# A change to a kernel

A Trainium2 kernel in Tile. Each change is traced through the code before it is run; then its result is given, and at the end why.

## The inputs

From the reference program:

~~~python
D_MODEL = 1024
BATCH = 1
SEQ = 256
DEPTH = 1
DEC_BATCH = 1
DEC_SEQ = 1024
PAST_LEN = 128
SG_HEADS = 4
SG_WIDTH = D_MODEL // 2
SG_HEAD_DIM = SG_WIDTH // SG_HEADS
SG_CHUNK = 128
GLA_HEADS = 4
GLA_K_WIDTH = D_MODEL // 4
GLA_V_WIDTH = D_MODEL // 2
GLA_DK = GLA_K_WIDTH // GLA_HEADS
GLA_DV = GLA_V_WIDTH // GLA_HEADS
GLA_CHUNK = 64
GLA_GATE_RANK = 16
GLA_GATE_NORMALIZER = 16.0
SPLIT_SIZES = (SG_WIDTH, SG_WIDTH, GLA_K_WIDTH, GLA_K_WIDTH, GLA_V_WIDTH, GLA_V_WIDTH, GLA_GATE_RANK, GLA_GATE_RANK)
SPLIT_IDX = tuple(int(i) for i in np.cumsum(SPLIT_SIZES)[:-1])
IN_COLS = int(sum(SPLIT_SIZES))
D_MIX = SG_WIDTH + GLA_V_WIDTH
D_FF = ((8 * D_MODEL // 3 + 127) // 128) * 128
CONV_WIDTH = 3
N_MOD = 6
EPS = 1e-6
kernel_name = "hymba_style_sg_gla_bidir_encoder"
_first_inputs = setup_inputs
_narrow_inputs = setup_inputs
~~~

The reference program's inputs, by name, type and shape:

~~~text
x_prompt: float32 [1, 256, 1024]
x_sample: float32 [1, 1024, 1024]
c_prompt: float32 [1, 1024]
c_sample: float32 [1, 1024]
w_ada: float32 [1, 1024, 6144]
b_ada: float32 [1, 6144]
g_pre_mix: float32 [1, 1024]
g_post_mix: float32 [1, 1024]
g_pre_ffn: float32 [1, 1024]
g_post_ffn: float32 [1, 1024]
w_in: float32 [1, 1024, 2592]
w_s: float32 [1, 4, 128, 128]
b_s: float32 [1, 4, 128]
g_vn: float32 [1, 512]
g_out_a: float32 [1, 512]
w_gf: float32 [1, 16, 256]
b_gf: float32 [1, 256]
w_gb: float32 [1, 16, 256]
b_gb: float32 [1, 256]
g_out_b: float32 [1, 512]
w_out: float32 [1, 1024, 1024]
w_up: float32 [1, 1024, 5632]
w_conv: float32 [1, 3, 5632]
b_conv: float32 [1, 5632]
w_down: float32 [1, 2816, 1024]
~~~

## The kernel

This version passes the check below.

~~~python
from contextlib import ExitStack
import concourse.bass as bass
import concourse.tile as tile
from concourse import mybir
from concourse.masks import make_identity
from concourse._compat import with_exitstack
F32 = mybir.dt.float32
F32R = mybir.dt.float32r
BF16 = mybir.dt.bfloat16
U8 = mybir.dt.uint8
AF = mybir.ActivationFunctionType
ALU = mybir.AluOpType
PSUM = bass.MemoryType.PSUM
DRAM = bass.MemoryType.DRAM
P = 128
D = 1024
KT = 8
NTOK = 1280
NT = 10
NH = 4
CH = 64
DFF = 2816
NFF = DFF // P
EPS = 1e-6
QKL_BLOCKS = ((0, 256), (256, 512), (768, 512))
@with_exitstack
def encoder_kernel(ctx: ExitStack, tc: tile.TileContext, x_prompt, x_sample, c_prompt, c_sample,
                   w_ada, b_ada, g_pre_mix, g_post_mix, g_pre_ffn, g_post_ffn, w_in, w_s, b_s,
                   g_vn, g_out_a, w_gf, b_gf, w_gb, b_gb, g_out_b, w_out, w_up, w_conv, b_conv,
                   w_down, out_p, out_s):
    nc = tc.nc
    w_ada, w_in, w_out, w_up, w_down = w_ada[0], w_in[0], w_out[0], w_up[0], w_down[0]
    def pool(name, bufs=1, side="left", space=None):
        if space is None:
            cm = tc.tile_pool(name=name, bufs=bufs, side=side, reuse_waits="tile")
        else:
            cm = tc.tile_pool(name=name, bufs=bufs, space=space)
        p = cm.__enter__()
        return p, lambda: cm.__exit__(None, None, None)
    def x_rows(t):
        return x_prompt[0, P * t:P * t + P, :] if t < 2 else x_sample[0, P * (t - 2):P * (t - 1), :]
    def out_rows(t):
        return out_p[0, P * t:P * t + P, :] if t < 2 else out_s[0, P * (t - 2):P * (t - 1), :]
    dram, dram_close = pool("scratch", space=DRAM)
    qk_d = [dram.tile([P, 2, NTOK], F32, name=f"qk_d{i}") for i in range(2)]
    vr_d = [dram.tile([NTOK, 512], F32, name=f"vr_d{i}") for i in range(2)]
    m_d = dram.tile([NTOK, D], F32, name="m_d")
    x1_d = dram.tile([NTOK, D], F32, name="x1_d")
    h2_d = dram.tile([P, KT, 640], F32, name="h2_d")
    cp, cp_close = pool("const")
    wp, wp_close = pool("wp", side="right")
    h1p, h1_close = pool("h1")
    wx, wx_close = pool("wx", side="right")
    gpa, gpa_close = pool("gpa", bufs=2, space=PSUM)
    gpb, gpb_close = pool("gpb", bufs=2, space=PSUM)
    mm, mm_close = pool("mm", bufs=4, space=PSUM)
    wstate = {"i": 0, "wx": wx, "nx": 5}
    gstate = [gpa, gpb]
    def gtile(name, shape=(P, 512)):
        gstate.reverse()
        return gstate[1].tile(list(shape), F32, tag="g", name=name)
    def wslot(name):
        i = wstate["i"]
        wstate["i"] += 1
        if i % (5 + wstate["nx"]) < 5:
            return wp.tile([P, 2, 512], F32R, tag="w", name=name, bufs=5)
        return wstate["wx"].tile([P, 2, 512], F32R, tag="w", name=name, bufs=wstate["nx"])
    def raw_tile(name):
        return wp.tile([P, 512], F32, tag="raw", name=name, bufs=3)
    def split(w, raw, eng=None):
        nc.scalar.activation(w[:, 0, :], raw, AF.Copy)
        (eng or nc.gpsimd).tensor_tensor(out=w[:, 1, :], in0=raw, in1=w[:, 0, :].bitcast(F32), op=ALU.subtract)
    def rstd_of(pl, ssq, n, scale, eps, tag):
        ms = pl.tile([P, n], F32, tag="rm_" + tag, name="ms", bufs=2)
        nc.gpsimd.tensor_scalar(ms, ssq, scale, eps, op0=ALU.mult, op1=ALU.add)
        r = pl.tile([P, n], F32, tag="rr_" + tag, name="rstd", bufs=2)
        nc.gpsimd.tensor_tensor(out=r, in0=ms, in1=mhalf.to_broadcast([P, n]) if n > 1 else mhalf, op=ALU.pow)
        return r
    nc.scalar.preload_act_table_set("natural_log_exp_and_others")
    ident = cp.tile([P, P], F32, name="ident")
    make_identity(nc, ident)
    mhalf = cp.tile([P, 1], F32, name="mhalf")
    nc.vector.memset(mhalf, -0.5)
    zcol = cp.tile([P, 16], F32, name="zcol")
    nc.vector.memset(zcol, 0.0)
    su, su_close = pool("startup", side="right")
    crt = raw_tile("craw")
    craw, craw2 = crt[0:16, 0:P], crt[0:16, P:2 * P]
    nc.sync.dma_start(craw[0:8, :], c_prompt[0].rearrange("(k p) -> k p", p=P))
    nc.sync.dma_start(craw[8:16, :], c_sample[0].rearrange("(k p) -> k p", p=P))
    rows1 = raw_tile("rows1")[0:100, 0:P]
    o = 0
    R1 = {}
    def put(name, ap, n):
        nonlocal o
        nc.scalar.dma_start(rows1[o:o + n, :], ap)
        R1[name] = o
        o += n
    r128 = lambda ap: ap.rearrange("(k p) -> k p", p=P)
    put("g_pre_mix", r128(g_pre_mix[0]), 8)
    put("b_ada", r128(b_ada[0]), 48)
    put("g_pre_ffn", r128(g_pre_ffn[0]), 8)
    put("g_post_mix", r128(g_post_mix[0]), 8)
    put("g_post_ffn", r128(g_post_ffn[0]), 8)
    put("b_s", b_s[0], 4)
    put("g_out_a", r128(g_out_a[0]), 4)
    put("g_out_b", r128(g_out_b[0]), 4)
    R1["bg"] = o
    nc.scalar.dma_start(rows1[o:o + 4, 0:64], b_gf[0].rearrange("(h d) -> h d", d=64))
    nc.scalar.dma_start(rows1[o:o + 4, 64:128], b_gb[0].rearrange("(h d) -> h d", d=64))
    o += 4
    n1 = o
    c1 = cp.tile([P, n1], F32, name="c1")
    cs = cp.tile([P, KT, 32], F32, name="cs")
    nc.vector.memset(cs, 0.0)
    csil = craw2
    nc.scalar.activation(csil, craw, AF.Exp, scale=-1.0)
    nc.vector.tensor_scalar(csil, csil, 1.0, None, op0=ALU.add)
    nc.vector.reciprocal(csil, csil)
    nc.vector.tensor_tensor(out=csil, in0=csil, in1=craw, op=ALU.mult)
    pt = gtile("pt_c")
    nc.tensor.transpose(pt[:, 0:16], csil, ident[0:16, 0:16])
    for s in range(2):
        nc.vector.tensor_copy(cs[:, :, s], pt[:, 8 * s:8 * s + 8])
    pt = gtile("pt_r1")
    nc.tensor.transpose(pt[:, 0:n1], rows1[0:n1, :], ident[0:n1, 0:n1])
    nc.vector.tensor_copy(c1, pt[:, 0:n1])
    def col(name, n):
        return c1[:, R1[name]:R1[name] + n]
    def bc2(ap, n):
        return ap.unsqueeze(2).to_broadcast([P, n, 2])
    def mod_finish(G, ps):
        mrow = raw_tile(f"mrow{G}")
        nc.scalar.activation(mrow, ps, AF.Copy)
        pt = gtile(f"pt_mod{G}", (P, 4, P))
        for j in range(4):
            nc.tensor.transpose(pt[:, j, :], mrow[:, P * j:P * j + P], ident)
        m = cp.tile([P, 16, 2], F32, name=f"modT{G}")
        nc.vector.tensor_tensor(
            out=m.rearrange("p (g j) s -> p g j s", g=4),
            in0=pt.rearrange("p j (g r) -> p g j r", g=4)[:, :, :, 0:2],
            in1=c1[:, R1["b_ada"] + 16 * G:R1["b_ada"] + 16 * G + 16].rearrange("p (g j) -> p g j", g=4)
            .unsqueeze(3).to_broadcast([P, 4, 4, 2]), op=ALU.add)
        return m
    xts = {}
    def load_x(t):
        xts[t] = su.tile([P, D], F32, tag="x", name=f"x{t}", bufs=3)
        nc.sync.dma_start(xts[t], x_rows(t))
    def prep_x(t):
        xt = xts[t]
        sq = raw_tile(f"sq{t}").bitcast(BF16)
        ssq = su.tile([P, 1], F32, tag="ssq", name=f"ssq{t}", bufs=3)
        nc.scalar.activation(sq, xt, AF.Square, accum_out=ssq)
        r = rstd_of(su, ssq, 1, 1.0 / D, EPS, "x")
        nc.vector.tensor_scalar(xt, xt, r, None, op0=ALU.mult)
    def transpose_x(t):
        xt = xts[t]
        for hf in range(2):
            pt = gtile(f"pt_x{t}_{hf}", (P, 4, P))
            for j in range(4):
                kt = 4 * hf + j
                nc.tensor.transpose(pt[:, j, :], xt[:, P * kt:P * kt + P], ident)
            c0 = P * t if t < 2 else P * ((t - 2) % 4)
            dst = xrs[t][:, 4 * hf:4 * hf + 4, c0:c0 + P]
            if hf:
                nc.scalar.activation(dst, pt, AF.Copy)
            else:
                nc.vector.tensor_copy(dst, pt)
    hh = h1p.tile([P, KT, NTOK], F32R, name="h1hi")
    hl = h1p.tile([P, KT, NTOK], F32R, name="h1lo")
    AB = cp.tile([P, KT, 2, 2], F32, name="AB")
    def prep_h1(t0, n, kt):
        s = 0 if t0 == 0 else 1
        xs = xrs[t0 // P][:, kt, 0:n]
        nc.vector.tensor_scalar(xs, xs, AB[:, kt, 1, s:s + 1], AB[:, kt, 0, s:s + 1], op0=ALU.mult, op1=ALU.add)
        hs = hh[:, kt, t0:t0 + n]
        nc.scalar.activation(hs, xs, AF.Copy)
        nc.vector.tensor_tensor(out=hl[:, kt, t0:t0 + n], in0=xs, in1=hs.bitcast(F32), op=ALU.subtract)
    def new_xr(t0):
        x = su.tile([P, KT, 512], F32, tag="xr", name=f"xr{t0}", bufs=1)
        xrs.update({t: x for t in range(t0, t0 + 4)})
    xrs = {t: x for x in [su.tile([P, KT, 256], F32, name="xr0")] for t in (0, 1)}
    new_xr(2)
    was, wqk = {}, {}
    for t in range(2, 5):
        load_x(t)
    rawl = raw_tile("rawl")[:, 0:256].rearrange("p (k c) -> p k c", k=KT)
    nc.sync.dma_start(rawl, w_in[:, 2560:2592].rearrange("(k p) c -> p k c", p=P))
    def load_kt(kt):
        was[kt] = su.tile([P, KT, 2, P], F32, tag="wa", name=f"wa{kt}", bufs=3)
        for c in range(2):
            nc.sync.dma_start(was[kt][:, :, c, :],
                              w_ada[:, D * c + P * kt:D * c + P * kt + P].rearrange("(k p) c -> p k c", p=P))
        raw = raw_tile(f"raw_qk{kt}")
        nc.sync.dma_start(raw, w_in[P * kt:P * kt + P, 1024:1536])
        wqk[kt] = wslot(f"wqk{kt}")
        split(wqk[kt], raw)
    mrows = {}
    def mod_mm(kt):
        ps = gpa.tile([P, 512], F32, tag="g", name=f"ps_mod0_{kt}")
        for k in range(KT):
            g = k % 4
            nc.tensor.matmul(ps[32 * g:32 * g + 32, 0:256], cs[:, k, :], was[kt][:, k].rearrange("p a c -> p (a c)"),
                             start=(k < 4), stop=(k >= 4))
        mrow = mrows[kt] = raw_tile(f"mrow0_{kt}")[:, 0:256]
        nc.scalar.activation(mrow, ps[:, 0:256], AF.Copy)
    def mod_tr(kt):
        mrow = mrows[kt]
        pt = gpa.tile([P, 512], F32, tag="g", name=f"pt_mod0_{kt}")
        for c in range(2):
            nc.tensor.transpose(pt[:, P * c:P * c + P], mrow[:, P * c:P * c + P], ident)
        ab = AB[:, kt]
        nc.vector.tensor_reduce(out=ab, in_=pt[:, 0:256].rearrange("p (c g r) -> p c r g", c=2, g=4)[:, :, 0:2, :],
                                op=ALU.add, axis=mybir.AxisListType.X)
        bcol = c1[:, R1["b_ada"] + kt:R1["b_ada"] + kt + 9:8]
        nc.vector.tensor_tensor(out=ab, in0=ab, in1=bcol.unsqueeze(2).to_broadcast([P, 2, 2]), op=ALU.add)
        gcol = c1[:, R1["g_pre_mix"] + kt:R1["g_pre_mix"] + kt + 1]
        nc.vector.tensor_scalar(ab[:, 1, :], ab[:, 1, :], 1.0, gcol, op0=ALU.add, op1=ALU.mult)
    wl = []
    for kh in range(2):
        w = wslot(f"wl{kh}")
        src = rawl[:, 4 * kh:4 * kh + 4, :].unsqueeze(2).to_broadcast([P, 4, 4, 32])
        v = lambda i: w[:, i, :].rearrange("p (k r c) -> p k r c", k=4, r=4)
        nc.scalar.activation(v(0), src, AF.Copy)
        nc.vector.tensor_tensor(out=v(1), in0=src, in1=v(0).bitcast(F32), op=ALU.subtract)
        wl.append(w)
    load_kt(0)
    for t in range(2, 5):
        prep_x(t)
    load_x(5)
    load_kt(1)
    prep_x(5)
    transpose_x(2)
    mod_mm(0)
    transpose_x(3)
    mod_tr(0)
    for t in range(4, 6):
        transpose_x(t)
    sg, sg_close = pool("sg")
    L = sg.tile([P, NTOK], F32R, name="L")
    def mm3(ps, pairs, mids):
        n = len(pairs)
        for i, (st, mv) in enumerate(pairs):
            for f in mids.get(i, ()):
                f()
            nc.tensor.matmul(ps, st, mv, start=(i == 0), stop=(i == n - 1))
    def qk_step(acc, kt):
        for t0, n, ct, ps in acc:
            if ct == 0:
                st = [wl[kt // 4][:, i, P * (kt % 4):P * (kt % 4) + P] for i in range(2)]
            else:
                st = [wqk[kt][:, i, P * (ct - 1):P * ct] for i in range(2)]
            for i, (w, h) in enumerate(((0, hh), (0, hl), (1, hh))):
                nc.tensor.matmul(ps, st[w], h[:, kt, t0:t0 + n], start=(kt == 0 and i == 0),
                                 stop=(kt == KT - 1 and i == 2), skip_group_check=True)
    def qk_done(acc):
        for t0, n, ct, ps in acc:
            if ct == 0:
                nc.scalar.activation(L[0:96, t0:t0 + n], ps[0:96], AF.Copy)
                nc.vector.tensor_tensor(out=L[32:64, t0:t0 + n], in0=ps[32:64],
                                        in1=L[32:64, t0:t0 + n].bitcast(F32), op=ALU.subtract)
            else:
                isq = ct < 3
                ev = sg.tile([P, 512], F32, tag="ev", name=f"ev{t0}_{ct}", bufs=2)
                nc.scalar.activation(ev[:, 0:n], ps, AF.Copy, scale=0.125 if isq else 1.0)
                nc.sync.dma_start(qk_d[(ct - 1) % 2][:, 0 if isq else 1, t0:t0 + n], ev[:, 0:n])
    def mtile(name):
        return mm.tile([P, 512], F32, tag="mm", name=name)
    acc = [(256, 512, ct, mtile(f"ps_qkS0_{ct}") if ct < 4 else gpb.tile([P, 512], F32, tag="g", name="ps_qkS0_4"))
           for ct in range(5)]
    for kt in range(KT):
        if kt + 2 < KT:
            load_kt(kt + 2)
        prep_h1(256, 512, kt)
        if kt + 1 < KT:
            mod_mm(kt + 1)
        qk_step(acc[:3], kt)
        if kt + 1 < KT:
            mod_tr(kt + 1)
        qk_step(acc[3:], kt)
        if kt in (1, 2):
            load_x(kt - 1)
        if kt in (3, 4):
            prep_x(kt - 3)
        if kt in (4, 5):
            transpose_x(kt - 4)
        if kt > 4:
            load_x(kt + 1)
    for kt in range(KT):
        prep_h1(0, 256, kt)
    qk_done(acc)
    new_xr(6)
    for t in range(6, 9):
        prep_x(t)
    load_x(9)
    prep_x(9)
    acc = [(0, 256, ct, (mtile(f"ps_qkP_{ct}") if ct < 4 else gpb.tile([P, 512], F32, tag="g", name="ps_qkP_4"))[:, 0:256])
           for ct in range(5)]
    for kt in range(KT):
        qk_step(acc, kt)
        if kt % 2 == 1:
            transpose_x(6 + kt // 2)
    for kt in range(KT):
        prep_h1(768, 512, kt)
    qk_done(acc)
    su_close()
    mo, mo_close = pool("mod", side="right")
    wgr = raw_tile("wgr")[0:96, :].rearrange("p (h c) -> p h c", h=NH)
    wg = sg.tile([96, NH, P], F32R, name="wg")
    nc.vector.memset(wgr, 0.0)
    for r in range(3):
        nc.scalar.dma_start(wgr[32 * r:32 * r + 16, :, 0:64], w_gf[0].rearrange("r (h d) -> r h d", d=64))
        nc.scalar.dma_start(wgr[32 * r + 16:32 * r + 32, :, 64:128], w_gb[0].rearrange("r (h d) -> r h d", d=64))
    nc.vector.tensor_copy(wg, wgr)
    nc.vector.tensor_tensor(out=wg[64:96], in0=wgr[64:96], in1=wg[64:96].bitcast(F32), op=ALU.subtract)
    gvn = sg.tile([P, 512], F32, name="gvn")
    nc.scalar.dma_start(gvn, g_vn.to_broadcast([P, 512]))
    wsr = raw_tile("wsr").rearrange("p (h c) -> p h c", h=NH)
    nc.scalar.dma_start(wsr, w_s[0].rearrange("h i j -> i h j"))
    wsT = sg.tile([P, NH, P], F32, name="wsT")
    mods, mwa = {}, {}
    msteps = [(G, k) for G in (1, 2) for k in range(KT)]
    def mod_load(i):
        G, k = msteps[i]
        mwa[i] = mo.tile([P, 2048], F32, tag="wa", name=f"wa{G}_{k}", bufs=3)
        nc.sync.dma_start(mwa[i], w_ada[P * k:P * k + P, 2048 * G:2048 * G + 2048])
    def mod_step(i):
        G, k = msteps[i]
        if k == 0:
            mods[G] = mtile(f"ps_mod{G}")
        w = mwa.pop(i)
        for g in range(4):
            nc.tensor.matmul(mods[G][32 * g:32 * g + 32, :], cs[:, k, :], w[:, 512 * g:512 * g + 512],
                             start=(k == 0), stop=(k == KT - 1))
        if i + 3 < len(msteps):
            mod_load(i + 3)
        if k == KT - 1:
            mods[G] = mod_finish(G, mods[G])
    for i in range(3):
        mod_load(i)
    mi = 0
    acc = [(768, 512, ct, mtile(f"ps_qkS1_{ct}") if ct < 3 else gpb.tile([P, 512], F32, tag="g", name=f"ps_qkS1_{ct}"))
           for ct in range(5)]
    for kt in range(KT):
        qk_step(acc, kt)
        if kt in (2, 4, 6):
            mod_step(mi)
            mi += 1
    qk_done(acc)
    pt = gtile("pt_ws", (P, NH, P))
    for h in range(NH):
        nc.tensor.transpose(pt[:, h, :], wsr[:, h, :], ident)
    nc.vector.tensor_copy(wsT, pt)
    def load_one(name, kt, ca, cb):
        raw = raw_tile(f"raw_{name}{kt}")
        nc.sync.dma_start(raw[:, 0:256], w_in[P * kt:P * kt + P, ca:ca + 256])
        nc.sync.dma_start(raw[:, 256:512], w_in[P * kt:P * kt + P, cb:cb + 256])
        w = wslot(f"w_{name}{kt}")
        split(w, raw, nc.vector if name == "a0" or kt % 2 else None)
        return w
    def group_mm(t, ws, name, mids):
        ps = mm.tile([P, 512], F32, tag="mm", name=f"ps_{name}{t}")
        ops = []
        for kt in range(KT):
            a, b = hh[:, kt, P * t:P * t + P], hl[:, kt, P * t:P * t + P]
            ops += [(a, ws[kt][:, 0, :]), (a, ws[kt][:, 1, :]), (b, ws[kt][:, 0, :])]
        mm3(ps, ops, mids)
        return ps
    def group_a(p, t, ws, mids):
        ps = group_mm(t, ws, f"ga{p}_", mids)
        vr = sg.tile([P, 512], F32, tag="ev", name=f"vr{p}_{t}", bufs=2)
        e = sg.tile([P, 256], F32, tag="er", name=f"er{p}_{t}", bufs=2)
        nc.scalar.activation(e, ps[:, 256:512], AF.Exp, scale=-1.0)
        nc.scalar.activation(vr[:, 0:256], ps[:, 0:256], AF.Copy)
        nc.scalar.activation(e, e, AF.Ln, bias=1.0)
        nc.scalar.activation(e, e, AF.Exp, scale=-1.0)
        nc.vector.tensor_tensor(out=vr[:, 256:512], in0=ps[:, 256:512], in1=e, op=ALU.mult)
        nc.sync.dma_start(vr_d[p][P * t:P * t + P, :], vr)
    sgs = {}
    def group_b(p, t, ws, mids):
        ps = group_mm(t, ws, f"gb{p}_", mids)
        pv = ps.rearrange("p (a h c) -> p a h c", a=2, h=2)
        st = sg.tile([P, 2, 6], F32, tag="bst", name="bst", bufs=2)
        mv = sg.tile([P, 2, 2], F32, tag="mv", name="mv", bufs=2)
        for i in range(2):
            nc.vector.bn_stats(st[:, i, :], pv[:, 1, i, :])
        for i in range(2):
            nc.vector.bn_aggr(mv[:, i, :], st[:, i, :])
        ua = sg.tile([P, 2, 2, P], F32, tag="ev", name="ua", bufs=2)
        u = ua[:, 0]
        nc.scalar.activation(u, pv[:, 0], AF.Copy)
        r = rstd_of(sg, mv[:, :, 1], 2, 1.0, EPS, "v")
        vn = sg.tile([P, 2, P], F32, tag="er", name="vn", bufs=2)
        for i in range(2):
            nc.vector.tensor_scalar(vn[:, i, :], pv[:, 1, i, :], mv[:, i, 0:1], r[:, i:i + 1],
                                    op0=ALU.subtract, op1=ALU.mult)
        sgs[(p, t)] = (ua, vn)
    def sg_mix(p, t):
        ua, vn = sgs.pop((p, t))
        u, a = ua[:, 0], ua[:, 1]
        mx = gtile(f"mx{p}_{t}")
        for i in range(2):
            nc.tensor.matmul(mx[:, P * i:P * i + P], wsT[:, 2 * p + i, :], vn[:, i, :], start=True, stop=True)
        nc.vector.tensor_tensor(out=a, in0=mx[:, 0:256].rearrange("p (h c) -> p h c", h=2),
                                in1=gvn[:, 256 * p:256 * p + 256].rearrange("p (h c) -> p h c", h=2), op=ALU.mult)
        ssq = sg.tile([P, 2], F32, tag="assq", name="assq", bufs=2)
        for i in range(2):
            bs = R1["b_s"] + 2 * p + i
            nc.vector.scalar_tensor_tensor(out=a[:, i, :], in0=a[:, i, :], scalar=c1[:, bs:bs + 1], in1=u[:, i, :],
                                           op0=ALU.add, op1=ALU.mult)
            nc.scalar.activation(vn[:, i, :], a[:, i, :], AF.Square, accum_out=ssq[:, i:i + 1])
        r = rstd_of(sg, ssq, 2, 1.0 / P, EPS, "a")
        for i in range(2):
            nc.gpsimd.tensor_scalar(a[:, i, :], a[:, i, :], r[:, i:i + 1], 0.0, op0=ALU.mult, op1=ALU.add)
        nc.sync.dma_start(m_d[P * t:P * t + P, 256 * p:256 * p + 256], a.rearrange("p h c -> p (h c)"))
    ga = wo = pm = None
    RING = 6
    def gla_setup():
        nonlocal smask, mask, T, scT, St, bdqs, klp
        smask = ga.tile([P, 256], F32, name="smask")
        nc.vector.memset(smask, 1.0)
        sm3 = smask.rearrange("p (c t) -> p c t", t=CH)
        nc.vector.memset(sm3[0:64, :, 0:1], 0.0)
        nc.vector.memset(sm3[64:128, :, CH - 1:CH], 0.0)
        mf = ga.tile([P, P], F32, name="mf")
        nc.gpsimd.memset(mf, 1.0)
        for half in range(2):
            rows = mf[64 * half:64 * half + 64]
            nc.gpsimd.affine_select(out=rows[:, 0:64], in_=rows[:, 0:64], compare_op=ALU.is_ge, fill=0.0,
                                    base=0, pattern=[[1, 64]], channel_multiplier=-1)
            nc.gpsimd.affine_select(out=rows[:, 64:128], in_=rows[:, 64:128], compare_op=ALU.is_ge, fill=0.0,
                                    base=0, pattern=[[-1, 64]], channel_multiplier=1)
        mask = ga.tile([P, P], U8, name="mask")
        nc.vector.tensor_copy(mask, mf)
        T = ga.tile([P, 2, P], F32, name="T")
        nc.gpsimd.memset(T, 0.0)
        scT = [ga.tile([P, 2, P], F32, name=f"scT{i}") for i in range(RING)]
        St = ga.tile([P, 4 * RING, P], F32, name="St")
        bdqs = [ga.tile([P, 4, P], F32, name=f"bdq{i}") for i in range(2)]
        klp = ga.tile([P, 4, P], F32, name="klp")
        for z in scT + bdqs + [klp]:
            nc.gpsimd.memset(z, 0.0)
    smask = mask = T = scT = St = bdqs = klp = None
    hst, pst, qds = {}, {}, {}
    def s0(n):
        h, i = n // 5, (n % 5 + 1) % 5
        p, hr = h // 2, 64 * (h % 2)
        t0 = 256 * i
        if n % 5 == 0:
            hst[h] = ga.tile([P, 20], F32, tag="dec", name=f"dec{h}", bufs=2)
        dec = hst[h]
        qd = qds[n] = ga.tile([P, 256], F32, tag="qd", name=f"qd{h}_{i}", bufs=8)
        qk = ga.tile([P, 2, 256], F32, tag="qk", name=f"qk{h}_{i}", bufs=2)
        for d in range(2):
            nc.sync.dma_start(qk[64 * d:64 * d + 64], qk_d[p][hr:hr + 64, :, t0:t0 + 256])
        z = gtile(f"z{h}_{i}")
        z = z[:, 0:256]
        nc.tensor.matmul(z, wg[:, h, :], L[0:96, t0:t0 + 256], start=True, stop=True)
        bg = c1[:, R1["bg"] + h:R1["bg"] + h + 1]
        az = ga.tile([P, 256], F32, tag="az", name="az", bufs=1)
        nc.scalar.activation(az, z, AF.Abs, bias=bg)
        g = ga.tile([P, 256], F32, tag="gg", name="gg", bufs=1)
        nc.vector.tensor_scalar(g, z, bg, 0.0, op0=ALU.add, op1=ALU.min)
        nc.scalar.activation(az, az, AF.Exp, scale=-1.0)
        nc.scalar.activation(az, az, AF.Ln, bias=1.0)
        nc.gpsimd.tensor_tensor(out=g, in0=g, in1=az, op=ALU.subtract)
        b = ga.tile([P, 256], F32, tag="b", name="b", bufs=1)
        nc.vector.tensor_tensor_scan(b[0:64], smask[0:64], g[0:64], 0.0, op0=ALU.mult, op1=ALU.add)
        nc.vector.tensor_tensor_scan(b[64:128, ::-1], smask[64:128, ::-1], g[64:128, ::-1], 0.0,
                                     op0=ALU.mult, op1=ALU.add)
        b3 = b.rearrange("p (c t) -> p c t", t=CH)
        g3 = g.rearrange("p (c t) -> p c t", t=CH)
        bl = ga.tile([P, 4], F32, tag="bl", name="bl", bufs=2)
        for d in range(2):
            rs = slice(64 * d, 64 * d + 64)
            nc.vector.tensor_copy(bl[rs], b3[rs, :, CH - 1] if d == 0 else b3[rs, :, 0])
        kd = ga.tile([P, 256], F32, tag="kd", name="kd", bufs=2)
        nc.scalar.activation(kd, b, AF.Exp, scale=-1.0 / 16)
        eb = ga.tile([P, 256], F32, tag="az", name="eb", bufs=1)
        nc.scalar.activation(eb, b, AF.Exp, scale=1.0 / 16)
        nc.vector.tensor_tensor(out=g3, in0=bl.unsqueeze(2).to_broadcast([P, 4, CH]), in1=b3, op=ALU.subtract)
        nc.scalar.activation(dec[:, 4 * i:4 * i + 4], bl, AF.Exp, scale=1.0 / 16)
        nc.gpsimd.tensor_tensor(out=kd, in0=qk[:, 1, :], in1=kd, op=ALU.mult)
        nc.gpsimd.tensor_tensor(out=qd, in0=qk[:, 0, :], in1=eb, op=ALU.mult)
        kl = ga.tile([P, 256], F32, tag="kl", name="kl", bufs=2)
        nc.scalar.activation(kl, g, AF.Exp, scale=1.0 / 16)
        nc.gpsimd.tensor_tensor(out=kl, in0=qk[:, 1, :], in1=kl, op=ALU.mult)
        qd3 = qd.rearrange("p (c t) -> p c t", t=CH)
        bdq = bdqs[n % 2]
        for d in range(2):
            rs = slice(64 * d, 64 * d + 64)
            nc.scalar.activation(bdq[rs, :, 64 * d:64 * d + 64], qd3[rs], AF.Copy)
        pst[n] = (kd, kl)
    def s1(n):
        h, i = n // 5, (n % 5 + 1) % 5
        p = h // 2
        kd, kl = pst.pop(n)
        bdq = bdqs[n % 2]
        v = ga.tile([P, 2, P], F32, tag="v", name=f"v{h}_{i}", bufs=7)
        nc.sync.dma_start(v, vr_d[p][256 * i:256 * i + 256, P * (h % 2):P * (h % 2) + P]
                          .rearrange("(t p) c -> p t c", p=P))
        sk = gtile(f"sc{h}_{i}", (P, 4, P))
        sc, pk = sk[:, 0:2], sk[:, 2:4]
        for c in range(4):
            r0 = 64 * (c % 2)
            nc.tensor.matmul(sc[r0:r0 + 64, c // 2, :], kd[:, 64 * c:64 * c + 64], bdq[:, c, :], start=True, stop=True)
        for j in range(2):
            nc.tensor.transpose(pk[:, j, :], kl[:, P * j:P * j + P], ident)
        nc.vector.copy_predicated(T, mask.unsqueeze(1).to_broadcast([P, 2, P]), sc)
        for d in range(2):
            rs = slice(64 * d, 64 * d + 64)
            nc.gpsimd.tensor_tensor(out=scT[n % RING][rs, :, 64 * d:64 * d + 64], in0=T[rs, :, 0:64],
                                    in1=T[rs, :, 64:128], op=ALU.add)
        kl4 = klp.rearrange("p (t e) c -> p t e c", e=2)
        for d in range(2):
            rs = slice(64 * d, 64 * d + 64)
            nc.vector.tensor_copy(kl4[rs, :, d, :], pk[rs])
        pst[n] = v
    def slot(n, j):
        return (4 * n + j) % (4 * RING)
    def s2(n):
        h, i = n // 5, (n % 5 + 1) % 5
        dec = hst[h]
        v = pst[n]
        ds = gtile(f"ds{h}_{i}", (P, 4, P))
        for c in range(4):
            nc.tensor.matmul(ds[:, c, :], klp[:, c, :], v[:, c // 2, :], start=True, stop=True)
        with tc.high_priority():
            if i < 2:
                nc.gpsimd.memset(St[0:64, slot(n, 0), :], 0.0)
            if i in (0, 4):
                nc.gpsimd.memset(St[64:128, slot(n, 3), :], 0.0)
            lo = 1 if i < 2 else 0
            if lo == 0 and n % RING == 0:
                nc.scalar.activation(St[64:128, slot(n, -1), :], ds[64:128, 0, :], AF.Copy)
                lo = 1
            nc.scalar.activation(St[64:128, slot(n, lo - 1):slot(n, 3), :], ds[64:128, lo:4, :], AF.Copy)
            for c in range(3 if i in (0, 4) else 4):
                nc.vector.scalar_tensor_tensor(out=St[0:64, slot(n, c + 1), :], in0=St[0:64, slot(n, c), :],
                                               scalar=dec[0:64, 4 * i + c:4 * i + c + 1], in1=ds[0:64, c, :],
                                               op0=ALU.mult, op1=ALU.add)
            if i in (0, 4):
                first = n if i == 0 else n - 3
                for c in range(4 * (n - first) + 2, 0, -1):
                    ci = 4 * (i - (n - first)) + c
                    nc.vector.scalar_tensor_tensor(out=St[64:128, slot(first, c - 1), :],
                                                   in0=St[64:128, slot(first, c), :],
                                                   scalar=dec[64:128, ci:ci + 1],
                                                   in1=St[64:128, slot(first, c - 1), :],
                                                   op0=ALU.mult, op1=ALU.add)
    def s3(h, i):
        p, n = h // 2, 5 * h + (i - 1) % 5
        v, qd = pst.pop(n), qds.pop(n)
        ro = 256 + P * (h % 2)
        sr = ga.tile([P, 2, P], F32, tag="sr", name=f"sr{h}_{i}", bufs=2)
        nc.sync.dma_start(sr, vr_d[p][256 * i:256 * i + 256, ro:ro + P].rearrange("(t p) c -> p t c", p=P))
        op = gtile(f"o{h}_{i}")
        op = op[:, 0:256].rearrange("p (t c) -> p t c", t=2)
        ssq = ga.tile([P, 2], F32, tag="ossq", name="ossq", bufs=2)
        ob = ga.tile([P, 2, P], F32, tag="ob", name="ob", bufs=2)
        for j in range(2):
            nc.tensor.matmul(op[:, j, :], scT[n % RING][:, j, :], v[:, j, :], start=True, stop=False,
                             skip_group_check=True)
            for e in range(2):
                c = 2 * j + e
                nc.tensor.matmul(op[64 * e:64 * e + 64, j, :], qd[:, 64 * c:64 * c + 64], St[:, slot(n, c), :],
                                 start=False, stop=(e == 1), skip_group_check=True)
        for j in range(2):
            nc.scalar.activation(ob[:, j, :], op[:, j, :], AF.Square, accum_out=ssq[:, j:j + 1])
        nc.vector.tensor_tensor(out=sr, in0=op, in1=sr, op=ALU.mult)
        r = rstd_of(ga, ssq, 2, 1.0 / P, EPS, "o")
        for j in range(2):
            nc.gpsimd.tensor_scalar(ob[:, j, :], sr[:, j, :], r[:, j:j + 1], 0.0, op0=ALU.mult, op1=ALU.add)
        nc.sync.dma_start(m_d[256 * i:256 * i + 256, 512 + P * h:512 + P * h + P].rearrange("(t p) c -> p t c", p=P), ob)
    groups = (("a0", 1536, 2048), ("a1", 1792, 2304), ("b0", 0, 512), ("b1", 256, 768))
    wts = {}
    def load_w(gi, kt):
        name, ca, cb = groups[gi]
        wts[(gi, kt)] = load_one(name, kt, ca, cb)
    wos = {}
    def load_wo(kt, n):
        gcol = col("g_out_a", 4)[:, kt:kt + 1] if kt < 4 else col("g_out_b", 4)[:, kt - 4:kt - 3]
        raw = raw_tile(f"raw_wo{kt}_{n}")
        nc.sync.dma_start(raw, w_out[P * kt:P * kt + P, 512 * n:512 * n + 512])
        if 2 * kt + n < 11:
            w = wo.tile([P, 2, 512], F32R, name=f"wo{kt}_{n}")
        else:
            w = wx.tile([P, 2, 512], F32R, tag="w", name=f"wo{kt}_{n}", bufs=5)
        nc.scalar.activation(w[:, 0, :], raw, AF.Copy, scale=gcol)
        nc.vector.scalar_tensor_tensor(out=w[:, 1, :], in0=raw, scalar=gcol, in1=w[:, 0, :].bitcast(F32),
                                       op0=ALU.mult, op1=ALU.subtract)
        wos[(kt, n)] = w
    mts, x1s = {}, {}
    def load_m(t, pl):
        mts[t] = pl.tile([P, D], F32, tag="m", name=f"m{t}", bufs=1)
        nc.sync.dma_start(mts[t], m_d[P * t:P * t + P, :])
    def transposed(src, name):
        pts = []
        for hf in range(2):
            pt = gtile(f"pt_{name}_{hf}", (P, 4, P))
            for j in range(4):
                kt = 4 * hf + j
                nc.tensor.transpose(pt[:, j, :], src[:, P * kt:P * kt + P], ident)
            pts.append(pt)
        return pts
    def prep_m(t, pl):
        m = mts[t]
        mh = pl.tile([P, KT, P], F32R, tag="mh", name=f"mh{t}", bufs=1)
        ml = pl.tile([P, KT, P], F32R, tag="ml", name=f"ml{t}", bufs=1)
        for hf, pt in enumerate(transposed(m, f"m{t}")):
            ks = slice(4 * hf, 4 * hf + 4)
            nc.scalar.activation(mh[:, ks, :], pt, AF.Copy)
            nc.vector.tensor_tensor(out=ml[:, ks, :], in0=pt, in1=mh[:, ks, :].bitcast(F32), op=ALU.subtract)
        mts[t] = (mh, ml)
    for kt in range(KT):
        load_w(0, kt)
    for g in range(4 * NT):
        gi, t = g // NT, g % NT
        mids = {}
        def at(i, fn):
            mids.setdefault(i, []).append(fn)
        if g == 7:
            mo_close()
            ga, ga_close = pool("gla", side="right")
            gla_setup()
        if 0 <= g - 8 < 20:
            at(0, lambda: s0(g - 8))
        if g > 20:
            at(23, lambda: sg_mix((g - 1) // NT - 2, (g - 1) % NT))
        for h in range(NH):
            for i in range(5):
                if g - 5 * h == 15 + (i - 1) % 5:
                    at(16, lambda h=h, i=i: s3(h, i))
        if 0 <= g - 10 < 20:
            at(18, lambda: s2(g - 10))
        if 0 <= g - 9 < 20:
            at(21, lambda: s1(g - 9))
        if g == 35:
            ga_close()
            wo, wo_close = pool("wo", side="right")
            pm, pm_close = pool("pm", side="right")
        if g >= 36:
            for kt in range(2 * (g - 36), 2 * (g - 36) + 2):
                for n in range(2):
                    if 2 * kt + n < 11:
                        load_wo(kt, n)
        if g == 36:
            load_m(0, pm)
        ws = [wts[(gi, kt)] for kt in range(KT)]
        if gi < 2:
            group_a(gi, t, ws, mids)
        else:
            group_b(gi - 2, t, ws, mids)
        for _ in range(2):
            if g < 7 and mi < len(msteps):
                mod_step(mi)
                mi += 1
        if t == NT - 1 and gi < 3:
            for kt in range(KT):
                load_w(gi + 1, kt)
    prep_m(0, pm)
    for i in range(11, 16):
        load_wo(i // 2, i % 2)
    def mix_mm(t, mids):
        mh, ml = mts.pop(t)
        ys = [mm.tile([P, 512], F32, tag="mm", name=f"y{t}_{n}") for n in range(2)]
        for kt in range(KT):
            for n in range(2):
                nc.tensor.matmul(ys[n], mh[:, kt, :], wos[(kt, n)][:, 0, :], start=(kt == 0), stop=False)
                nc.tensor.matmul(ys[n], mh[:, kt, :], wos[(kt, n)][:, 1, :], start=False, stop=False)
            for n in range(2):
                nc.tensor.matmul(ys[n], ml[:, kt, :], wos[(kt, n)][:, 0, :], start=False, stop=(kt == KT - 1))
            for f in mids.get(kt, ()):
                f()
        return ys
    ys0 = mix_mm(0, {0: [lambda: sg_mix(1, NT - 1)]})
    sg_close()
    h1_close()
    h2p, h2_close = pool("h2")
    tx, tx_close = pool("mixout")
    Gbc = tx.tile([P, 2, D], F32, name="G1")
    def gate_bcast(dst, gate, gname, new_ps):
        gc = cp.tile([P, KT, 2], F32, tag="gc", name="gc", bufs=2)
        nc.vector.tensor_tensor(out=gc, in0=gate, in1=bc2(col(gname, 8), 8), op=ALU.mult)
        for s in range(2):
            for hf in range(2):
                pt = new_ps(f"pt_{gname}{s}{hf}")
                for j in range(4):
                    kt = 4 * hf + j
                    nc.tensor.matmul(pt[:, j, :], gc[:, kt, s:s + 1].to_broadcast([P, P]), ident, start=True, stop=True)
                nc.vector.tensor_copy(dst[:, s, 512 * hf:512 * hf + 512].rearrange("p (j c) -> p j c", j=4), pt)
    A2 = cp.tile([P, KT, 2], F32, name="A2")
    nc.vector.scalar_tensor_tensor(out=A2, in0=mods[2][:, 0:8, :], scalar=1.0, in1=bc2(col("g_pre_ffn", 8), 8),
                                   op0=ALU.add, op1=ALU.mult)
    B2 = mods[1][:, 8:16, :]
    HC = 644
    h2 = h2p.tile([P, 2, KT, HC], F32R, name="h2_0")
    halo = cp.tile([P, 2, KT, 1], F32R, name="halo")
    z16 = zcol.rearrange("p (a b) -> p a b", a=2).unsqueeze(3)
    for cc in (0, 257, 258):
        nc.scalar.activation(h2[:, :, :, cc:cc + 1], z16, AF.Copy)
    def mix_out(t, ys):
        s = 0 if t < 2 else 1
        xt = tx.tile([P, D], F32, tag="x", name=f"xb{t}", bufs=1)
        nc.sync.dma_start(xt, x_rows(t))
        x1 = tx.tile([P, D], F32, tag="x1", name=f"x1_{t}", bufs=2)
        ssq = tx.tile([P, 2], F32, tag="ssq", name="yssq", bufs=2)
        for n in range(2):
            nc.scalar.activation(x1[:, 512 * n:512 * n + 512], ys[n], AF.Square, accum_out=ssq[:, n:n + 1])
        s1_ = tx.tile([P, 1], F32, tag="s1", name="s1", bufs=2)
        nc.gpsimd.tensor_tensor(out=s1_, in0=ssq[:, 0:1], in1=ssq[:, 1:2], op=ALU.add)
        r = rstd_of(tx, s1_, 1, 1.0 / D, EPS, "y")
        for n in range(2):
            cs_ = slice(512 * n, 512 * n + 512)
            nc.vector.scalar_tensor_tensor(out=x1[:, cs_], in0=ys[n], scalar=r, in1=Gbc[:, s, cs_],
                                           op0=ALU.mult, op1=ALU.mult)
        nc.vector.tensor_tensor(out=x1, in0=x1, in1=xt, op=ALU.add)
        nc.sync.dma_start(x1_d[P * t:P * t + P, :], x1)
        if t > 5:
            return
        s2_ = tx.tile([P, 1], F32, tag="s2", name="s2", bufs=2)
        nc.scalar.activation(xt, x1, AF.Square, accum_out=s2_)
        r = rstd_of(tx, s2_, 1, 1.0 / D, EPS, "z")
        nc.vector.tensor_scalar(x1, x1, r, None, op0=ALU.mult)
        x1s[t] = x1
    def prep_h2(t, halves):
        s = 0 if t < 2 else 1
        for hf in range(2):
            pt = gtile(f"pt_h2_{t}_{hf}", (P, 4, P))
            for j in range(4):
                nc.tensor.transpose(pt[:, j, :], halves[hf][:, P * j:P * j + P], ident)
            for j in range(4):
                kt = 4 * hf + j
                nc.vector.tensor_scalar(pt[:, j, :], pt[:, j, :], A2[:, kt, s:s + 1], B2[:, kt, s:s + 1],
                                        op0=ALU.mult, op1=ALU.add)
            ks = slice(4 * hf, 4 * hf + 4)
            for tt, c0, n, j0 in h2_dst(t):
                dh, dl, src = h2[:, 0, ks, c0:c0 + n], h2[:, 1, ks, c0:c0 + n], pt[:, :, j0:j0 + n]
                nc.scalar.activation(dh, src, AF.Copy)
                nc.vector.tensor_tensor(out=dl, in0=src, in1=dh.bitcast(F32), op=ALU.subtract)
    blk_now = [0]
    def h2_dst(t):
        if blk_now[0] == 0:
            if t == 5:
                return [(t, 643, 1, 0)]
            return [(t, 1 + P * t if t < 2 else 259 + P * (t - 2), P, 0)]
        return [(t, 1 + P * (t - 5), P, 0)]
    load_m(1, tx)
    load_m(2, pm)
    gate_bcast(Gbc, mods[1][:, 0:8, :], "g_post_mix", lambda n: gtile(n, (P, 4, P)))
    prep_m(1, tx)
    mix_out(0, ys0)
    for t in range(1, NT):
        mids = {}
        if t + 1 < NT:
            mids[3] = [lambda: prep_m(t + 1, pm if t % 2 else tx)]
            if t + 2 < NT:
                mids[3].append(lambda: load_m(t + 2, tx if t % 2 else pm))
        if 0 < t <= 6:
            mids[7] = [lambda: prep_h2(t - 1, (x1s[t - 1][:, 0:512], x1s[t - 1][:, 512:1024]))]
        mix_out(t, mix_mm(t, mids))
    nc.scalar.activation(halo, h2[:, :, :, 642:643].bitcast(F32), AF.Copy)
    rows2 = tx.tile([P, 2, P], F32, name="rows2")
    nc.vector.memset(rows2, 0.0)
    nc.scalar.dma_start(rows2[0:44, 0, :], r128(b_conv[0]))
    nc.scalar.dma_start(rows2[44:88, 0, :], r128(w_conv[0, 0]))
    nc.scalar.dma_start(rows2[0:44, 1, :], r128(w_conv[0, 1]))
    nc.scalar.dma_start(rows2[44:88, 1, :], r128(w_conv[0, 2]))
    c2 = cp.tile([P, 4, 44], F32, name="c2")
    pt = gtile("pt_r2")
    for i in range(2):
        nc.tensor.transpose(pt[:, 128 * i:128 * i + 128], rows2[:, i, :], ident)
    nc.vector.tensor_copy(c2.rearrange("p (i a) c -> p i a c", i=2),
                          pt[:, 0:256].rearrange("p (i c) -> p i c", i=2)[:, :, 0:88].rearrange("p i (a c) -> p i a c", a=2))
    tx_close()
    pm_close()
    wo_close()
    wx_close()
    mm_close()
    gpb_close()
    gstate[:] = [gpa, gpa]
    ff, ff_close = pool("ff", side="right")
    gg, gg_close = pool("g")
    fp, fp_close = pool("fp", bufs=3, space=PSUM)
    Gbc2 = ff.tile([P, 2, D], F32, name="G2")
    gate_bcast(Gbc2, mods[2][:, 8:16, :], "g_post_ffn", lambda n: gtile(n, (P, 4, P)))
    def fslot(name):
        return wp.tile([P, 2, 512], F32R, tag="w", name=name, bufs=5)
    for blk in range(2):
        if blk == 0:
            cols, bank = 644, (322, 322)
            toff = [0, 128, 258, 386, 514]
        else:
            cols, bank = 642, (322, 320)
            toff = [P * j for j in range(5)]
        nv = cols - 2
        gts = []
        for f in range(NFF):
            accs = []
            for half in range(2):
                fi = f + NFF * half
                ps = fp.tile([P, 2, 512], F32, tag="f", name=f"up{blk}_{fi}")
                ws = []
                for kh in range(2):
                    raw = raw_tile(f"raw_up{blk}_{fi}_{kh}")
                    nc.sync.dma_start(raw.rearrange("p (k c) -> p k c", k=4),
                                      w_up[512 * kh:512 * kh + 512, P * fi:P * fi + P].rearrange("(k p) c -> p k c", p=P))
                    w = fslot(f"wu{blk}_{fi}_{kh}")
                    split(w, raw)
                    ws.append(w)
                outs = [ps[:, 0, 512 - bank[0]:512], ps[:, 1, 0:bank[1]]]
                cr = [slice(0, bank[0]), slice(bank[0], cols)]
                for kt in range(KT):
                    w = ws[kt // 4]
                    sth, stl = (w[:, i, P * (kt % 4):P * (kt % 4) + P] for i in range(2))
                    for b_ in range(2):
                        nc.tensor.matmul(outs[b_], sth, h2[:, 0, kt, cr[b_]], start=(kt == 0), stop=False)
                        nc.tensor.matmul(outs[b_], sth, h2[:, 1, kt, cr[b_]], start=False, stop=False)
                    for b_ in range(2):
                        nc.tensor.matmul(outs[b_], stl, h2[:, 0, kt, cr[b_]], start=False, stop=(kt == KT - 1))
                o0 = 512 - bank[0]
                u = ps.rearrange("p a b -> p (a b)")[:, o0:o0 + cols]
                acc = ff.tile([P, 642], F32, tag=f"acc{half}", name=f"acc{half}", bufs=1)
                cc = lambda i: c2[:, i, fi:fi + 1]
                nc.scalar.activation(acc[:, 0:nv], u[:, 1:1 + nv], AF.Identity, scale=cc(2), bias=cc(0))
                nc.vector.scalar_tensor_tensor(out=acc[:, 0:nv], in0=u[:, 0:nv], scalar=cc(1), in1=acc[:, 0:nv],
                                               op0=ALU.mult, op1=ALU.add)
                nc.vector.scalar_tensor_tensor(out=acc[:, 0:nv], in0=u[:, 2:2 + nv], scalar=cc(3), in1=acc[:, 0:nv],
                                               op0=ALU.mult, op1=ALU.add)
                accs.append(acc)
            ag, av = accs[0][:, 0:nv], accs[1][:, 0:nv]
            nc.scalar.activation(ag, ag, AF.Silu)
            nc.vector.tensor_tensor(out=av, in0=ag, in1=av, op=ALU.mult)
            gt = gg.tile([P, 2, 642], F32R, tag=f"g{f}", name=f"g{blk}_{f}", bufs=1)
            nc.scalar.activation(gt[:, 0, 0:nv], av, AF.Copy)
            nc.vector.tensor_tensor(out=gt[:, 1, 0:nv], in0=av, in1=gt[:, 0, 0:nv].bitcast(F32), op=ALU.subtract)
            gts.append(gt)
        if blk == 0:
            nc.scalar.activation(h2[:, :, :, 0:1], halo.bitcast(F32), AF.Copy)
            nc.scalar.activation(h2[:, :, :, 641:642], z16, AF.Copy)
            blk_now[0] = 1
        def next_h2(t):
            xh = [ff.tile([P, 642], F32, tag=f"acc{q}", name=f"xh{t}_{q}", bufs=1)[:, 0:512] for q in range(2)]
            sq2 = ff.tile([P, 2], F32, tag="sq2", name=f"sq2_{t}", bufs=1)
            jk = ff.tile([P, 512], BF16, tag="junk", name=f"junkh{t}", bufs=1)
            for q in range(2):
                nc.sync.dma_start(xh[q], x1_d[P * t:P * t + P, 512 * q:512 * q + 512])
                nc.scalar.activation(jk, xh[q], AF.Square, accum_out=sq2[:, q:q + 1])
            s1_ = ff.tile([P, 1], F32, tag="s1", name="s1h", bufs=2)
            nc.gpsimd.tensor_tensor(out=s1_, in0=sq2[:, 0:1], in1=sq2[:, 1:2], op=ALU.add)
            r = rstd_of(ff, s1_, 1, 1.0 / D, EPS, "h")
            for q in range(2):
                nc.vector.tensor_scalar(xh[q], xh[q], r, None, op0=ALU.mult)
            return xh
        y0 = ff.tile([P, 5, 512], F32, tag="y0", name=f"y0_{blk}", bufs=1)
        ssq = ff.tile([P, 5, 2], F32, tag="ssq", name=f"fssq{blk}", bufs=1)
        junk = ff.tile([P, 512], BF16, tag="junk", name=f"junk{blk}", bufs=1)
        KS = 3
        pend = None
        for n in range(2):
            pss = [fp.tile([P, 2, 512], F32, tag="f", name=f"dn{blk}_{n}_{i}") for i in range(3)]
            yv = [pss[j // 2][:, j % 2, :] for j in range(5)]
            def load_dn(k):
                raw = raw_tile(f"raw_dn{blk}_{n}_{k}")
                nc.sync.dma_start(raw, w_down[P * k:P * k + P, 512 * n:512 * n + 512])
                w = fslot(f"wd{blk}_{n}_{k}")
                split(w, raw)
                return w
            def down(j, k, w):
                a, b = (gts[k][:, i, toff[j]:toff[j] + P] for i in range(2))
                nc.tensor.matmul(yv[j], a, w[:, 0, :], start=(k == 0), stop=False)
                nc.tensor.matmul(yv[j], a, w[:, 1, :], start=False, stop=False)
                nc.tensor.matmul(yv[j], b, w[:, 0, :], start=False, stop=(k == NFF - 1))
            for k in range(NFF - KS):
                w = load_dn(k)
                if blk == 0 and n == 0 and k >= 3 and k % 2 == 1 and k < 15:
                    if pend:
                        prep_h2(*pend)
                    t = 5 + (k - 3) // 2
                    pend = (t, next_h2(t)) if t < NT else None
                for j in range(5):
                    down(j, k, w)
            last = [load_dn(k) for k in range(NFF - KS, NFF)]
            if n == 1:
                xo, y1 = [], []
                for j in range(5):
                    t = 5 * blk + j
                    xo.append(gg.tile([P, 1284], F32, tag=f"g{3 + j}", name=f"xo{t}", bufs=1))
                    nc.sync.dma_start(xo[j][:, 0:D], x1_d[P * t:P * t + P, :])
                    y1.append(gg.tile([P, 1284], F32, tag=f"g{8 + j}", name=f"y1_{t}", bufs=1))
            for j in range(5):
                t = 5 * blk + j
                s = 0 if t < 2 else 1
                if j % 2 == 0:
                    for i, w in enumerate(last):
                        for jj in range(j, min(j + 2, 5)):
                            down(jj, NFF - KS + i, w)
                yd = y0[:, j, :] if n == 0 else y1[j][:, 0:512]
                nc.scalar.activation(junk, yv[j], AF.Square, accum_out=ssq[:, j, n:n + 1])
                nc.vector.tensor_tensor(out=yd, in0=yv[j], in1=Gbc2[:, s, 512 * n:512 * n + 512], op=ALU.mult)
                if n == 0:
                    continue
                s1_ = ff.tile([P, 1], F32, tag="s1", name="s1", bufs=2)
                nc.gpsimd.tensor_tensor(out=s1_, in0=ssq[:, j, 0:1], in1=ssq[:, j, 1:2], op=ALU.add)
                r = rstd_of(ff, s1_, 1, 1.0 / D, EPS, "f")
                for q, yy in enumerate((y0[:, j, :], yd)):
                    xs = xo[j][:, 512 * q:512 * q + 512]
                    nc.vector.scalar_tensor_tensor(out=xs, in0=yy, scalar=r, in1=xs, op0=ALU.mult, op1=ALU.add)
                    nc.sync.dma_start(out_rows(t)[:, 512 * q:512 * q + 512], xs)
    for close in (fp_close, gpa_close, gg_close, ff_close, h2_close, wp_close, cp_close, dram_close):
        close()
_INS = ["x_prompt", "x_sample", "c_prompt", "c_sample", "w_ada", "b_ada", "g_pre_mix", "g_post_mix", "g_pre_ffn",
        "g_post_ffn", "w_in", "w_s", "b_s", "g_vn", "g_out_a", "w_gf", "b_gf", "w_gb", "b_gb", "g_out_b", "w_out",
        "w_up", "w_conv", "b_conv", "w_down"]
_OUTS = [((1, 256, 1024), "float32"), ((1, 1024, 1024), "float32")]
def kernel(**inputs):
    import numpy as _np
    import concourse.bacc as _bacc
    import concourse.tile as _tile
    from concourse import mybir as _mybir
    from concourse.bass_utils import run_bass_kernel_spmd as _run
    nc = _bacc.Bacc("TRN2", target_bir_lowering=False, num_devices=1)
    arrays, args = {}, []
    for name in _INS:
        a = _np.ascontiguousarray(inputs[name])
        arrays[f"in_{name}_dram"] = a
        args.append(nc.dram_tensor(f"in_{name}_dram", a.shape, _mybir.dt.from_np(a.dtype), kind="ExternalInput").ap())
    for i, (shape, dtype) in enumerate(_OUTS):
        dt = _mybir.dt.from_np(_np.dtype(dtype))
        args.append(nc.dram_tensor(f"out_{i}_dram", shape, dt, kind="ExternalOutput").ap())
    with _tile.TileContext(nc) as tc, tc.manual_schedule(engines={_mybir.EngineType.PE}):
        encoder_kernel(tc, *args)
    r = _run(nc, [arrays], core_ids=[0])
    return tuple(r.results[0][f"out_{i}_dram"] for i in range(len(_OUTS)))
~~~

## The check

Each version is built for the chip and then run in the instruction-level simulator with its race detector on. The run must end, and the outputs must be finite and agree with the reference within bounds. A version can fail by a data race, a semaphore race, a deadlock, NaN or inf, wrong values, a read of memory that it has not written, or a refusal by the build. The simulator fills memory that was never written with NaN and refuses most reads of bytes that still belong to an earlier tile. Tile gives a tile its slot at its first write; tiles of one tag take their slots in the order in which the code first writes them, while other ready work may be reordered; a deadlock over slots is found when the kernel is built.

## Change 1, to the kernel above

~~~diff
--- before.py
+++ after.py
@@ -52,13 +52,13 @@
     h1p, h1_close = pool("h1")
     wx, wx_close = pool("wx", side="right")
     gpa, gpa_close = pool("gpa", bufs=2, space=PSUM)
-    gpb, gpb_close = pool("gpb", bufs=2, space=PSUM)
-    mm, mm_close = pool("mm", bufs=4, space=PSUM)
+    gpb, gpb_close = pool("gpb", bufs=3, space=PSUM)
+    mm, mm_close = pool("mm", bufs=3, space=PSUM)
     wstate = {"i": 0, "wx": wx, "nx": 5}
-    gstate = [gpa, gpb]
+    gstate = [gpa, gpb, gpa, gpb, gpb]
     def gtile(name, shape=(P, 512)):
-        gstate.reverse()
-        return gstate[1].tile(list(shape), F32, tag="g", name=name)
+        gstate.append(gstate.pop(0))
+        return gstate[-1].tile(list(shape), F32, tag="g", name=name)
     def wslot(name):
         i = wstate["i"]
         wstate["i"] += 1
@@ -266,7 +266,7 @@
                 nc.sync.dma_start(qk_d[(ct - 1) % 2][:, 0 if isq else 1, t0:t0 + n], ev[:, 0:n])
     def mtile(name):
         return mm.tile([P, 512], F32, tag="mm", name=name)
-    acc = [(256, 512, ct, mtile(f"ps_qkS0_{ct}") if ct < 4 else gpb.tile([P, 512], F32, tag="g", name="ps_qkS0_4"))
+    acc = [(256, 512, ct, mtile(f"ps_qkS0_{ct}") if ct < 3 else gpb.tile([P, 512], F32, tag="g", name=f"ps_qkS0_{ct}"))
            for ct in range(5)]
     for kt in range(KT):
         if kt + 2 < KT:
@@ -294,7 +294,7 @@
         prep_x(t)
     load_x(9)
     prep_x(9)
-    acc = [(0, 256, ct, (mtile(f"ps_qkP_{ct}") if ct < 4 else gpb.tile([P, 512], F32, tag="g", name="ps_qkP_4"))[:, 0:256])
+    acc = [(0, 256, ct, (mtile(f"ps_qkP_{ct}") if ct < 3 else gpb.tile([P, 512], F32, tag="g", name=f"ps_qkP_{ct}"))[:, 0:256])
            for ct in range(5)]
     for kt in range(KT):
         qk_step(acc, kt)
@@ -339,7 +339,7 @@
     for i in range(3):
         mod_load(i)
     mi = 0
-    acc = [(768, 512, ct, mtile(f"ps_qkS1_{ct}") if ct < 3 else gpb.tile([P, 512], F32, tag="g", name=f"ps_qkS1_{ct}"))
+    acc = [(768, 512, ct, mtile(f"ps_qkS1_{ct}") if ct < 2 else gpb.tile([P, 512], F32, tag="g", name=f"ps_qkS1_{ct}"))
            for ct in range(5)]
     for kt in range(KT):
         qk_step(acc, kt)
@@ -663,7 +663,7 @@
         load_wo(i // 2, i % 2)
     def mix_mm(t, mids):
         mh, ml = mts.pop(t)
-        ys = [mm.tile([P, 512], F32, tag="mm", name=f"y{t}_{n}") for n in range(2)]
+        ys = [mtile(f"y{t}_0"), gpb.tile([P, 512], F32, tag="g", name=f"y{t}_1")]
         for kt in range(KT):
             for n in range(2):
                 nc.tensor.matmul(ys[n], mh[:, kt, :], wos[(kt, n)][:, 0, :], start=(kt == 0), stop=False)
@@ -673,6 +673,7 @@
             for f in mids.get(kt, ()):
                 f()
         return ys
+    gstate[:] = [gpa, gpa, gpb]
     ys0 = mix_mm(0, {0: [lambda: sg_mix(1, NT - 1)]})
     sg_close()
     h1_close()
@@ -778,7 +779,7 @@
     wx_close()
     mm_close()
     gpb_close()
-    gstate[:] = [gpa, gpa]
+    gstate[:] = [gpa]
     ff, ff_close = pool("ff", side="right")
     gg, gg_close = pool("g")
     fp, fp_close = pool("fp", bufs=3, space=PSUM)
~~~

### Trace

1. The hunks in order.
- Hunk 1: `gpb` goes from 2 to 3 bufs and `mm` from 4 to 3. `gstate` becomes a five-entry list, and `gtile` rotates it with `append(pop(0))` and returns the last entry.
- Hunk 2: in the S0 accumulators, ct 0-2 come from `mm`, ct 3-4 from `gpb`.
- Hunk 3: the same for the P accumulators, each sliced to 256 columns.
- Hunk 4: in the S1 accumulators, ct 0-1 come from `mm`, ct 2-4 from `gpb`.
- Hunk 5: in `mix_mm`, y0 comes from `mm` and y1 from `gpb`.
- Hunk 6: `gstate[:] = [gpa, gpa, gpb]` before `mix_mm(0, ...)`.
- Hunk 7: `gstate[:] = [gpa]` after `gpb_close()`.

2. Bank total. Each tile of `[P, 512]` F32 is 2048 bytes per partition, one bank. `gpa` 2 + `gpb` 3 + `mm` 3 = 8 banks, which the Trainium skill's PSUM page gives as the whole of PSUM. Later `mm_close()` and `gpb_close()` free 6 banks. `fp` has 3 bufs of `[P, 2, 512]`, 6 banks, beside `gpa` at 2: again 8. The close order is still the reverse of the open order. Space closes.

3. Rotation. The first call pops `gpa`, appends it and returns it, so calls give gpa, gpb, gpa, gpb, gpb and repeat. Over any five calls `gpa` is used twice, with 2 slots, and `gpb` three times, with 3 slots. With nothing held, a slot comes back after five tiles, where it was four. With `[gpa]`, pop and append leave one entry and `[-1]` is `gpa`. The direct users of `gpa`, `mod_mm` and `mod_tr`, did not move.

4. Phase S0. `ps_qkS0_3` and `ps_qkS0_4` hold two of three `gpb` slots from `qk_step(acc[3:], 0)` until `qk_done`. Could a transpose starve? `transpose_x` runs at kt 4 and 5, two gtiles each. One `gpb` slot remains. Even on consecutive gpb, gpb calls, the first tile is read by `tensor_copy(dst, pt)` or `activation(dst, pt, AF.Copy)` before the second is written. Those readers need only the `xr0` destination, which has its own allocation, and no later PE work. A long-held accumulator beside recycling tiles needs a free slot rather than a fixed ring position. The earlier kernel resolves which applies: with two slots and `ps_qkS0_4` held, four alternating gtiles put two through `gpb`, which a fixed ring could not do. First-write order also holds: both accumulators are written at kt 0, the gtiles at kt 4.

5. Startup on `gpa`. Between `mod_mm(0)` and `mod_tr(0)`, `transpose_x(3)` takes two gtiles. The `mod_mm` tile is read by `nc.scalar.activation(mrow, ps[:, 0:256], AF.Copy)`, which depends only on a raw slot and those matmuls. The slot returns with no need of later PE work.

6. Phase P. `ps_qkP_3` and `ps_qkP_4` need two slots while S0 holds two of three. The reads that free them are `qk_done(acc)` for S0, written before the P steps; the `ev` ring of 2 drains through DMAs to `qk_d`. The P tiles are first written at kt 0, `transpose_x(6)` comes at kt 1, and one slot is left, as in step 4. Their destination `xr6` waits for the readers of `xr2`, the `prep_h1(256, 512, kt)` instructions, all traced earlier. The three `mm` accumulators take every `mm` slot, and no `mtile` call occurs inside P.

7. Phase S1. Three `gpb` accumulators fill all three slots. Is there a gtile before `qk_done(acc)`? The loop calls `mod_step` at kt 2, 4 and 6 with mi = 0, 1, 2, so k = 0, 1, 2. `mod_finish`, the only gtile user there, needs k = 7. `pt_ws` comes after `qk_done`. In `mm`, ct 0, ct 1 and `ps_mod1` make 3 of 3. The `ps_mod1` tile is first written at kt 2, after the two accumulators and after P's last `mm` tile was evacuated. This closes exactly, with no slot spare.

8. Group loop on `mm`. `ps_mod1` stays until step 7. Steps 3,4 run after g 0; 5,6 after g 1; 7,8 after g 2; step 15 after g 6. So two slots serve groups 0, 1 and 2: each group tile is read by `group_a`'s activations and multiply, needing no later matmul. At g 2, step 7 copies `mods[1]` into `mrow1`, and the PE transposes wait for that copy before `ps_mod2` starts. `mrow1` needs a raw slot: the preceding raw tiles are those of `load_w(0, kt)`, freed by their splits, and `load_w(1, kt)` comes only at g 9. The next `mm` user finds a slot. After g 6 all three are for groups.

9. Middle trip, g = 20. The order is s0(12) at 0, s3 at 16, s2(10) at 18, s1(11) at 21. PE keeps this order, so each gtile reader must not need later PE work.
- `z` readers need the single `az`; its prior holder `eb` is released by the `qd` product. `qd` has 8 slots, and `qd(n-1)` needs `s3(n-9)`, run at g = n+6, before `s0(n-1)` at g = n+7.
- `ds` readers write `St` slots last read by `s3(n-6)` at g = n+9; `s2(n)` is at n+10.
- `sk` readers use `T`, `scT` and `klp`; `klp(n)` is written after `s2(n-1)` in the same group (18 before 21).

No reader waits forward. From g 21 `sg_mix` takes one more gtile, with readers on DVE writing `a`, an existing tile. The last trip, g = 39, has just that one.

10. `prep_m(0, pm)` calls `transposed`, which holds two gtiles at once. The possible pairs gpa/gpb, gpb/gpa and gpb/gpb fit. Under the new list a gpa/gpa pair takes at most the two `gpa` slots, and earlier `gpa` tiles have independent readers: fits.

11. Mix phase. y0_1 sits in `gpb` across `sg_mix(1, 9)`, the four `gate_bcast` tiles and `prep_m(1, tx)`. Two `gpb` slots remain. For t = 1, y1_1 is needed while y0_1 may be unread: at most 2 held, third free for one gtile in three. `mix_out(0, ys0)` needs `Gbc`, whose broadcasts precede it on PE, so y0_1 is released. For t = 5, `prep_h2(4, ...)` at kt 7 needs `x1s[4]`, produced by `mix_out(4)` from earlier results. For t = 9 nothing follows kt 7. First-write order: y_0 then y_1 at kt 0, before gtiles at `mids[0]`, 3 or 7. `mm` holds one y per t of 3.

12. Accumulation bits. The PSUM page of the Trainium skill says `first_mm` clears a whole bank for the quadrants written. Each accumulator, in whichever pool, owns a bank, so no other live group shares it. P's 256-column slice starts fresh at kt 0 on all 256 columns. Bank conflicts between engines are covered by Tile's tracking of same-bank accesses inside a tensor and by slot release across tensors.

13. Close. `pt_r2` may land in `gpb`, but is copied into `c2` before `gpb_close()`. After it, all gtiles (`G2`, `prep_h2` in blk 0) come from `gpa`, since the list holds nothing else. Names and scope: `mtile` is defined before `mix_mm` runs; no operand changed engine or shape.

14. Weighing. No fault was met. The tightest place is S1, with `gpb` at 3 of 3 and `mm` at 3 of 3. It closes by `if k == KT - 1` in `mod_step`, which keeps `mod_finish` and its gtile out of that loop. Next is the y1 tile in `gpb`, closed by `mix_out` needing only earlier PE work. The remaining doubt is the build's slot scheduler. The forecast is that the version passes.

Verdict before the run: it passes the check (chance of passing: 92 in 100).

### Result

The version passed the check.

## Why change 1 passed

A near version deadlocked:

~~~text
DeadlockException: Deadlock detected!
Tile ps_mod1_992 (needed by I-993, InstMatmult from kernel.py::333) is waiting for a slot of tag 'mm' of pool 'mm' (bufs=3); all of that tag's slots are held by ps_qkS1_0_942, ps_qkS1_1_943, ps_qkS1_2_944.
Tile wa1_3_997 (needed by I-998, InstDMACopy from kernel.py::326) is waiting for a slot of tag 'wa' of pool 'mod' (bufs=3); all of that tag's slots are held by wa1_0_936, wa1_1_938, wa1_2_940.
Tile raw_a05_1136 (needed by I-1137, InstDMACopy from kernel.py::356) is waiting for a slot of tag 'raw' of pool 'wp' (bufs=3); all of that tag's slots are held by raw_a03_1124, raw_a04_1130, wsr_933.
[cut]
~~~

From that version to this one:

~~~diff
--- before.py
+++ after.py
@@ -340,5 +340,5 @@
         mod_load(i)
     mi = 0
-    acc = [(768, 512, ct, mtile(f"ps_qkS1_{ct}") if ct < 3 else gpb.tile([P, 512], F32, tag="g", name=f"ps_qkS1_{ct}"))
+    acc = [(768, 512, ct, mtile(f"ps_qkS1_{ct}") if ct < 2 else gpb.tile([P, 512], F32, tag="g", name=f"ps_qkS1_{ct}"))
            for ct in range(5)]
     for kt in range(KT):
~~~

The tightest place is the S1 loop. With `mm` cut to `bufs=3`, `ps_qkS1_0` and `ps_qkS1_1` occupy two slots from kt 0 until `qk_done(acc)`. Inside the loop, at kt 2, `mod_step` takes `mods[G] = mtile(f"ps_mod{G}")`, the third. The guard `ct < 2` leaves that slot free and sends three accumulators to `gpb`, which now has three slots. No gtile competes there: steps 0, 1 and 2 have k = 0, 1 and 2, `mod_finish` needs `k == KT - 1`, and `pt_ws` follows `qk_done`.

The near version kept `ct < 3`. Its message names the result: `ps_mod1_992` waits for tag `mm` while `ps_qkS1_0_942`, `ps_qkS1_1_943` and `ps_qkS1_2_944` hold all three slots. They are released only after the kt 7 matmuls, which PE, listed in `tc.manual_schedule`, likely keeps behind the blocked one. The `wa1_3_997` wait is likely a consequence, since `wa1_0_936` is released by that same step; the message does not rank the waits.

The original kernel kept `ct < 3` safely because `mm` had `bufs=4`. The deciding rule, that a tile waits for a free slot of its tag, comes from the code's counts and the build message. The near version gave no program, so nothing reaches a chip.

The trace in hindsight. The forecast was right. Step 7 decided it: `ct 0, ct 1 and ps_mod1 make 3 of 3`, with the accumulators written at kt 0 and `ps_mod1` at kt 2, and three accumulators filling `gpb` with no gtile inside the loop. Recounted, this agrees with the code and with the near version's message. One detail of step 9 is false: the `ds` readers do not write only slots last read by `s3(n-6)`. For i = 1, 2 and 3, the c = 3 pass of `s2(n)` writes `slot(n, 4)`, which is `slot(n-5, 0)` in the ring of 24, last read by `s3(n-5)` at g = n+10. That is the same group as `s2(n)`, and it is safe because `s3` is placed at 16 and `s2` at 18, so the step's conclusion stands. The doubt left in step 14, the build's slot scheduler, is settled for this version by the pass. Step 4 inferred free-slot allocation, rather than a fixed ring position, from the passing kernel's counts, not from a printed rule. Chip behaviour was not run.

To carry over. When slots move from one PSUM pool to another, recount every span where accumulators stay open and include tiles first written inside the loop, such as `ps_mod1` at kt 2. On an engine kept in written order, a tile needed midway cannot wait for a slot that only the loop's end releases.
